# A change to a kernel

A Trainium2 kernel in raw Bass. Each change is traced through the code before it is run; then its result is given, and at the end why.

## The inputs

From the reference program:

~~~python
D_MODEL = 2048
BATCH = 1
SEQ = 256
DEPTH = 1
POOL_WINDOWS = (2, 4, 8, 16)
POOL_GROUPS = 4
POOL_WIDTH = D_MODEL // 2
POOL_GROUP_DIM = POOL_WIDTH // POOL_GROUPS
GLA_HEADS = 4
GLA_KEY_DIM = D_MODEL // 2
GLA_VALUE_DIM = D_MODEL
GLA_HEAD_K = GLA_KEY_DIM // GLA_HEADS
GLA_HEAD_V = GLA_VALUE_DIM // GLA_HEADS
GLA_GATE_RANK = 16
GLA_GATE_TAU = 16.0
GLA_CHUNK = 64
D_FF = -(-8 * D_MODEL // (3 * 256)) * 256
N_BRANCHES = 2
EPS = 1e-6
IN_SIZES = (POOL_WIDTH, GLA_KEY_DIM, GLA_KEY_DIM, GLA_VALUE_DIM, GLA_GATE_RANK, GLA_VALUE_DIM, N_BRANCHES * D_MODEL)
D_IN = sum(IN_SIZES)
DEPTH_2 = 2
MEM_TOKENS = 256
ROPE_THETA = 10000.0
Q_BLOCK = 128
MLA_HEADS = D_MODEL // 256
QK_NOPE_DIM = 128
QK_ROPE_DIM = 64
QK_HEAD_DIM = QK_NOPE_DIM + QK_ROPE_DIM
V_HEAD_DIM = 128
Q_LORA_RANK = D_MODEL // 4
KV_LORA_RANK = D_MODEL // 8
MLA_WIDTH = MLA_HEADS * V_HEAD_DIM
CONV_WIDTH = D_MODEL // 4
CONV_K = 3
MEM_HEADS = 4
MEM_HEAD_DIM = D_MODEL // 16
def setup_inputs(seed=0):
    out = dict(first_inputs(seed))
    for name, value in second_inputs(seed + 1).items():
        if name != "x":
            out[name + "_2"] = value
    return out
def setup_inputs(seed=0):
    import zlib
    import numpy as np
    out = dict(_drawn_inputs(seed))
    spreads = {}
    factors = {'b_branch_gates': 8.0,
     'q_norm_g_2': 8.0,
     'kv_norm_g_2': 8.0,
     'mem_norm_g_2': 8.0,
     'post_norm_g_2': 3.627}
    for name, (base, spread) in spreads.items():
        noise = np.random.default_rng([zlib.crc32(name.encode()), seed]).standard_normal(out[name].shape)
        drawn = base * np.exp(spread * noise) if base else spread * noise
        out[name] = __import__('jax').numpy.asarray(drawn.astype(out[name].dtype))
    for name, factor in factors.items():
        out[name] = (out[name] * factor).astype(out[name].dtype)
    return out
~~~

## The kernel

This version passes the check below. Parts that the changes do not touch are left out, as marked.

~~~python
from contextlib import ExitStack
import numpy as np
import concourse.bass as bass
from concourse import mybir
F32 = mybir.dt.float32
F32R = mybir.dt.float32r
I32 = mybir.dt.int32
ACT = mybir.ActivationFunctionType
ALU = mybir.AluOpType
AX = mybir.AxisListType
T = 256
DM = 2048
# ... lines 13 to 37 left out
def shape_constants():
# ... lines 39 to 54 left out
    for g, w in enumerate((2, 4, 8, 16)):
        for t in range(256):
            lo = max(t + 1 - w, 0)
# ... lines 58 to 67 left out
def weight_groups(a):
# ... lines 69 to 95 left out
    def down(part):
        c0, n = PARTS[part]
        rows = a["w_ffn_down"][0][c0 * 512:(c0 + n) * 512, :]
# ... lines 99 to 109 left out
    for l in range(2):
# ... lines 111 to 113 left out
        def uq(j):
            add(f"uq{l}{j}", "qlT", w_q, 384 * j, 384, range(4), ev=("a", 2))
        def ukv(j):
# ... lines 117 to 144 left out
        self.first, self.end, self.evac, self.slabs, self.slab_at = {}, {}, {}, [], []
# ... lines 146 to 180 left out
SQ = counted([*((f"h{h}", 2) for h in range(4)), ("wo0", 2), ("wo1", 2), ("wo2", 2), ("wo3", 2),
              ("r0", 8), *((f"d{c}", 2) for c in range(4)), ("r1", 8),
              *((f"{n}0", 2) for n in ("ql", "kv")), *((f"o0{c}", 2) for c in range(4)), ("r2", 8),
              *((f"{n}1", 2) for n in ("ql", "kv")), *((f"o1{c}", 2) for c in range(4))])
# ... lines 185 to 188 left out
RP = counted([("tab", 21), *(x for l in range(2) for x in ((f"kv{l}", 7), *((f"uq{l}{j}", 6) for j in range(4))))])
BETWEEN = ("mv1", "mk1")
ADDS, TURNS = (4, 6, 8, 11), 9
# ... lines 192 to 203 stand in the diff
        self.engine, self.seen = engine, {}
    def wait_ge(self, sem, value):
        if self.seen.get(id(sem), 0) < value:
            self.seen[id(sem)] = value
            self.engine.wait_ge(sem, value)
class Memory:
    pass
def buffers(nc, ctx):
    m = Memory()
    base = 1152
    def at(name, shape, off, dt=F32):
        return nc.alloc_sbuf_tensor_at(name, shape, dt, offset=base + int(off * 1024))
    def halves(name, nk, off_h, off_l):
        return at(name + "h", [128, nk, T], off_h, F32R), at(name + "l", [128, nk, T], off_l, F32R)
    RA, RB, RC = 68, 100, 132
    m.pm = [ctx.enter_context(nc.psum_tensor(f"pm{i}", [128, 2, 512], F32)) for i in range(2)]
    m.pb = {i: ctx.enter_context(nc.psum_tensor(f"pb{i}", [128, 512], F32)) for i in (4, 5, 6, 7)}
# ... lines 221 to 278 left out
    m.FST = [at(f"fst{i}", [128, 2, 512], RC + 32 + 4 * i) for i in range(2)]
    m.fT = [halves("fT0", 12, RA, RA + 12), halves("fT1", 12, RC + 40, RC + 52)]
# ... lines 281 to 285 left out
    m.yT = halves("yT", 16, RA, RA + 16)
    m.qlT = halves("qlT", 4, RA + 8, RA + 24)
    m.kvT = halves("kvT", 2, RA + 6, RA + 22)
    m.qT = [halves(f"qT{i}", 2, RC + 16 + 4 * i, RC + 18 + 4 * i) for i in range(2)]
    m.qTr = [halves(f"qTr{i}", 1, RC + 24 + 2 * i, RC + 25 + 2 * i) for i in range(2)]
    m.kT = [halves(f"kT{i}", 2, RC + 28 + 4 * i, RC + 30 + 4 * i) for i in range(2)]
    m.qmT = halves("qmT", 4, RC + 28, RC + 32)
    m.mkS = halves("mkS", 4, RC + 36, RC + 40)
    m.vt = at("vt", [128, 2, 8, 128], RC + 36)
    m.gates = [at(f"gt{i}", [128, 2, 512], RC + 44 + 4 * i) for i in range(4)]
# ... lines 296 to 301 stand in the diff
    m.rtmp = [at(f"rt{i}", [128, 2, 2, 32], 220 + 0.5 * i) for i in range(4)]
    m.cosT = at("cosT", [128, 2, 32], 222)
    m.sinT = at("sinT", [128, 2, 32], 222.25)
    m.invf = at("invf", [128, 32], 222.5)
    m.posi = at("posi", [128, 2], 222.625, I32)
    m.WO2 = at("WO2", [128, 2, DM], RC + 16)
    m.BC3 = at("BC3", [128, DM], RC + 36)
    m.uT = [at(f"uT{l}", [128, 4, T], 200 + 8 * l) for l in range(2)]
    m.cT = [at(f"cT{l}", [128, 4, T], 204 + 8 * l) for l in range(2)]
    m.acts = {"hT": m.hT, "paT": m.paT, "mixT": m.mixT, "memT": m.memT, "x2T": m.x2T, "fT0": m.fT[0], "fT1": m.fT[1],
              "xT3": m.xT3, "qlT": m.qlT, "kvT": m.kvT, "yT": m.yT}
# ... lines 313 to 320 left out
    m.three = stat(2)
# ... lines 322 to 346 left out
    return next(i for i, (_, end) in enumerate(PIECES) if k < end)
def ready(p, act, k, layer):
    if act in ("hT", "x2T", "xT3"):
        n = {"hT": 0, "x2T": 0, "xT3": 16 * (layer + 1)}[act]
# ... lines 351 to 356 left out
        return "mem_l", k // 4 + 1 if act == "memT" else {"memA": 4, "memB": 20}[act] + k + 1
    if act in ("qlT", "kvT"):
        return act[:2] + "_l", (4 if act == "qlT" else 2) * layer + k + 1
# ... lines 360 to 366 stand in the diff
    x_in = a["x"].rearrange("b (h p) d -> p (b h) d", p=128)
    def load(j):
        g, kts, _ = p.slabs[j]
        r = m.raw[j % NRAW][:, 0:len(kts) * g.n].rearrange("p (k n) -> p k n", n=g.n)
        o = 0
        for ap, n in g.cols:
            if j >= NRAW:
                w.wait_ge(s["lo"], p.split[j - NRAW])
# ... lines 375 to 381 left out
        e.dma_start(dst[:, :], src.broadcast_to([128, DM])).then_inc(s["d_bc"], 16)
    def memory_again(n):
        for c in range(4):
# ... lines 385 to 391 stand in the diff
                w.wait_ge(s["f_l"], 22)
            e.dma_start(m.memS[n][c % 2][:, :, :], a["memT"][:, 4 * c:4 * c + 4, :]).then_inc(s[f"d_m{c}"], 16)
    def across(src, sem, at0, waits):
        for a in range(4):
            for r in range(4):
                if r % 2 == 0:
                    yield at0 + 2 * a + r // 2
# ... lines 399 to 402 left out
    def background():
        yield 9
        e.dma_start(m.poolM[:, :, :, :].rearrange("p a g t -> p (a g t)"), cpool).then_inc(s["d_pm"], 16)
        yield 13
        e.dma_start(m.wpool[:, :, :], a["w_pool"][0].rearrange("g (c p) d -> p (g c) d", p=128)).then_inc(s["d_wp"], 16)
        yield 30
        e.dma_start(m.wgu[:, :], a["w_gate_up"]).then_inc(s["d_wgu"], 16)
        for c in range(2):
            e.dma_start(m.BI[c][:, :], a["b_gate"][0:1, part(c)].broadcast_to([128, 512])).then_inc(s["d_bg"], 16)
# ... lines 412 to 415 left out
        for n in range(8):
# ... lines 417 to 422 left out
            else:
# ... lines 424 to 430 left out
                w.wait_ge(s["ev_d"], p.evac[f"g{'ab'[br]}{c - 1}"])
            e.dma_start(m.BI[br][:, :], b_br[br:br + 1, part(c)].broadcast_to([128, 512])).then_inc(s[f"d_bi{br}"], 16)
        yield p.end["ya3"] + 1
        w.wait_ge(s["mm"], p.end["ya3"])
# ... lines 435 to 441 left out
        for c in range(4):
            yield 483 + 3 * c
            w.wait_ge(s["mm"], p.end["yb3"])
# ... lines 445 to 448 left out
            e.dma_start(m.X[:, :, part(c)], x_in[:, :, part(c)]).then_inc(s["d_x"], 16)
        yield p.end["d20"] + 1
        w.wait_ge(s["mm"], p.end["mv0"])
# ... lines 452 to 457 stand in the diff
            if l == 0:
                yield from memory_again(1)
    for j in range(NRAW):
# ... lines 461 to 463 left out
    e.dma_start(m.gain[:, 16:G_END], gains[:, 16:G_END]).then_inc(s["d_gain"], 16)
    e.dma_start(m.ident[:, :], cst[:, C_ID:C_ID + 128]).then_inc(s["d_id"], 16)
# ... lines 466 to 477 left out
    for half in range(2):
# ... lines 479 to 493 left out
        for half in range(2):
# ... lines 495 to 497 left out
        for half in range(2):
# ... lines 499 to 517 left out
    for half in range(2):
# ... lines 519 to 521 left out
def tensor_program(nc, s, m, p):
    e = nc.tensor
    w = Waits(e)
    pb, ident = m.pb, m.ident
    bank = {}
    def free(b):
        if b in bank:
            w.wait_ge(s[bank[b][0]], bank[b][1])
    def turn(b, j, src):
        w.wait_ge(s["d_id"], 16)
        for half in range(2):
            o = j * T + half * 128
            ins = e.transpose(pb[b][:, o:o + 128], src[half], ident[:, :])
        return ins
    def turn_pair(b, src, f0):
        for j in range(2):
            ins = turn(b, j, [src[:, half, (f0 + j) * 128:(f0 + j + 1) * 128] for half in range(2)])
        return ins
    def row_sums(at0, src, sem, value, done, stat):
# ... lines 541 to 544 left out
        for half in range(2):
            ins = e.matmul(pb[5][:, half:half + 1], src[:, half * 128:half * 128 + 128], m.ones, start=True, stop=True)
        ins.then_inc(s[done], 1)
        bank[5] = ("st_v", RS[stat])
    def pool(c):
        for i in range(2):
# ... lines 551 to 555 left out
            for f in range(2):
# ... lines 557 to 559 left out
                ins = e.matmul(pb[4 + i][:, o + 128:o + T], late, win[:, 1, 128:T], start=False, stop=True,
                               skip_group_check=True)
            ins.then_inc(s["pool_m"], 1)
        for i in range(2):
# ... lines 564 to 567 left out
            for f in range(2):
                o, cols = pb[4 + i][:, f * T:(f + 1) * T], slice(f * 128, (f + 1) * 128)
                for h in range(2):
# ... lines 571 to 573 left out
                    ins = e.matmul(o, wh[:, cols], dl, start=False, stop=(h == 1))
# ... lines 575 to 587 left out
    def head(h):
        V, E = m.HV[h], m.E
        at0 = p.end[f"v{h}"]
# ... lines 591 to 594 left out
        for half in range(2):
            for ft in range(2):
                c0, o = h * 256 + ft * 128, half * 256 + ft * 128
                ins = e.matmul(pb[4][:, o:o + 128], m.la[:, half, c0:c0 + 128], m.cM[:, half * 128:half * 128 + 128],
                               start=True, stop=True)
        ins.then_inc(s["sc_m"], 1)
        bank[4] = ("g_c", 2 * h + 1)
        for i in range(2):
# ... lines 603 to 605 left out
            for j in range(4):
                for ft in range(2):
                    ins = e.matmul(pb[4 + i][:, j * 128:j * 128 + 128], E[:, 4 * i + j, 0, ft, :], E[:, 4 * i + j, 1, ft, :],
# ... lines 609 to 614 left out
        for half, of in ((0, ((0, 0),)), (1, ((2, 0), (1, 1)))):
            for i, (block, rows) in enumerate(of):
                for n, (x, y) in enumerate(((0, 0), (0, 1), (1, 0))):
                    ins = e.matmul(pb[4 + half][:, :], m.ATS[x][:, block, :], V[y][:, rows, :], start=(i == 0 and n == 0),
                                   stop=(block < 2 and n == 2))
            ins.then_inc(s["av_m"], 1)
        bank[4], bank[5] = ("on_d", 2 * h + 1), ("on_d", 2 * h + 2)
# ... lines 622 to 644 left out
    def lat_turns(l, name, n, at0):
        S = m.S2[S2_OF[name]]
# ... lines 647 to 654 left out
    def attention(l, r, which):
        idx = 2 * (6 * l + r)
        if which == 0:
# ... lines 658 to 660 left out
            if r < 2:
# ... lines 662 to 664 left out
                for ln in range(2):
                    h = 2 * r + ln
                    for qh in range(2):
# ... lines 668 to 670 left out
                        ins = e.matmul(o, m.qmT[1][:, h, qs], m.mkS[0][:, h, :], start=False, stop=True)
                    ins.then_inc(s["sc"], 1)
            else:
# ... lines 674 to 678 left out
                for ln in range(2):
                    for qh in range(2):
# ... lines 681 to 685 left out
                        ins = e.matmul(o, m.qTr[j][ln][:, 0, qs], m.kpeT[1][:, 0, :], start=False, stop=True)
                    ins.then_inc(s["sc"], 1)
        if which == 1:
            for ln in range(2):
                free(6 + ln)
                w.wait_ge(s["ex"], 2 * (idx + ln) + 2)
                for kk in range(2):
                    ins = turn(6 + ln, kk, [m.P[ln][:, qh, kk * 128:kk * 128 + 128] for qh in range(2)])
                ins.then_inc(s["pt_t"], 1)
                bank[6 + ln] = ("pt_c", idx + ln + 1)
        if which == 2:
            for ln in range(2):
                h = 2 * r + ln if r < 2 else 2 * (r - 2) + ln
                w.wait_ge(s["pt_c"], idx + ln + 1)
                for qh in range(2):
                    for kk in range(2):
                        v = m.mv[l][:, kk, h * 128:h * 128 + 128] if r < 2 else m.vt[:, kk, h, :]
                        ins = e.matmul(pb[4 + ln][:, qh * 128:qh * 128 + 128], m.PT[ln][:, kk, qh * 128:qh * 128 + 128], v,
# ... lines 704 to 728 stand in the diff
        yield from lat_turns(l, "kv", 1, L + 39)
        yield L + 41
        free(7)
        w.wait_ge(s["rp"], RP[f"kv{l}"])
        turn(7, 0, [m.kpd[:, half, :] for half in range(2)]).then_inc(s["kp_t"], 1)
        bank[7] = ("kp_l", l + 1)
        for i in range(2):
            yield L + 50 + 2 * i
            free(6 + i)
            w.wait_ge(s["ev_a"], p.evac[f"qm{l}"])
            turn_pair(6 + i, m.S2[S2_OF["qm"]], 2 * i).then_inc(s["qm_t"], 1)
            bank[6 + i] = ("qm_l", 2 * l + i + 1)
        for r in range(2):
# ... lines 742 to 767 stand in the diff
            w.wait_ge(s["ev_d"], p.evac[f"xi{l}"])
            turn_pair(6 + i, m.S2[0], 2 * i).then_inc(s["u_t"], 1)
            bank[6 + i] = ("u_c", 2 * l + i + 1)
        for i in range(2):
            yield L + 186 + i
            free(6 + i)
            w.wait_ge(s["ev_d"], p.evac[f"gb{l}_"])
            turn_pair(6 + i, m.gates[2], 2 * i).then_inc(s["gb_t"], 1)
            bank[6 + i] = ("gbm", 2 * l + i + 1)
# ... lines 777 to 798 left out
    for i, g in enumerate(p.groups):
# ... lines 800 to 803 left out
        for k in g.kts:
# ... lines 805 to 808 left out
            if k == g.kts[0] and i >= 2:
                before = p.groups[i - 2]
# ... lines 811 to 826 left out
            at0 = (n - p.slabs[j][2]) * g.n
            c = slice(at0, at0 + g.n)
            first, last = k == g.kts[0], k == g.kts[-1]
            if g.swap:
# ... lines 831 to 834 left out
                ins = e.matmul(o, hs, al[:, kk, :], start=False, stop=last)
            elif n == 0:
                for x, y, sem in ((ah, h, "hi"), (al, h, "hT_l"), (ah, l, "lo")):
                    w.wait_ge(s[sem], 1)
                    for half in range(2):
                        ins = e.matmul(acc[:, half, :], x[:, 0, half * 128:half * 128 + 128], y[:, c], start=(sem == "hi"),
                                       stop=False)
            elif g.name.startswith("ukv"):
# ... lines 843 to 848 left out
                for half in range(2):
# ... lines 850 to 852 left out
                    ins = e.matmul(o, al[:, kk, t], h[:, c], start=False, stop=last, skip_group_check=True)
            else:
                for half in range(1 if g.name == LAST else 2):
# ... lines 856 to 859 left out
                    ins = e.matmul(o, al[:, kk, t], h[:, c], start=False, stop=last)
# ... lines 861 to 876 left out
def scalar_program(nc, s, m, xT, lead, p):
# ... lines 878 to 894 left out
    def view(b, n=2):
        return m.pb[b][:, 0:n * T].rearrange("p (n t) -> p n t", t=T)
# ... lines 897 to 902 left out
        for half in range(2):
# ... lines 904 to 911 left out
    def high_gain(b, dst, k0, gname, g0, sem):
        w.wait_ge(s["d_gain"], 16)
        for j in range(2):
            e.activation(dst[:, k0 + j, :], view(b)[:, j, :], ACT.Copy, scale=m.gcol(gname, g0 + j)).then_inc(s[sem], 1)
    def taken(i, name, dst, func=ACT.Copy, scale=None, n=512):
        acc = m.pm[p.groups.index(p.g[name]) % 2]
        w.wait_ge(s["mm"], p.end[name])
        for half in range(2):
            e.activation(dst[:, half, 0:n], acc[:, half, 0:n], func, scale=m.rs[scale][:, half:half + 1]
                         ).then_inc(s["ev_a"], 1)
    def out_squares(name, key, c):
        acc = m.pm[p.groups.index(p.g[name]) % 2]
        w.wait_ge(s["mm"], p.end[name])
        for half in range(2):
            squares(acc[:, half, :], m.ssq[key][:, half * 4 + c:half * 4 + c + 1])
    def out_last(name, dst):
        acc = m.pm[p.groups.index(p.g[name]) % 2]
        for half in range(2):
            e.activation(dst[:, half, part(3)], acc[:, half, :], ACT.Copy).then_inc(s["ev_a"], 1)
    def attention(l, r, which):
        idx = 2 * (6 * l + r)
        if which == 0:
            for ln in range(2):
                nb, ls = m.lane[ln][1], m.lane[ln][2]
# ... lines 936 to 973 stand in the diff
        w.wait_ge(s["mm"], p.end[name])
        w.wait_ge(s["sc"], 12 * l + 4)
        w.wait_ge(s["pv"], 12 * l + 4)
        if j >= 2:
            w.wait_ge(s["sc"], 12 * l + 2 * j + 2)
        e.activation(m.vt[:, :, 2 * j:2 * j + 2, :], acc[:, 1, :].rearrange("p (a h d) -> p a h d", a=2, h=2), ACT.Copy
                     ).then_inc(s["uk_c"], 1)
        e.activation(m.kT[j % 2][0][:, :, :], acc[:, 0, :].rearrange("p (n t) -> p n t", n=2), ACT.Copy
                     ).then_inc(s["uk_c"], 1)
    def gate_taken(l, g):
        w.wait_ge(s["rstd"], RS[f"r{l + 1}"])
        if l:
            w.wait_ge(s["ys"], 24)
            w.wait_ge(s["gb_t"], 2)
            w.wait_ge(s["mk_t"], 4)
        taken(0, f"gt{l}{g}", m.gates[g], ACT.Silu, f"r{l + 1}")
    def memory_high(n, c):
        yield p.first[MEM_FROM[n]] + MEM_SPLITS[n][c]
        if n:
            w.wait_ge(s["ys"], 24)
            w.wait_ge(s["gb_t"], 2)
        else:
            w.wait_ge(s["mm"], p.end["d23"])
# ... lines 997 to 1000 left out
    def residual_high(r, i, b, gname, over):
        w.wait_ge(s["xt_t"], 8 * r + i + 1)
        w.wait_ge(s["mm"], p.end[over])
# ... lines 1004 to 1006 left out
        for half in range(2):
            squares(m.X[:, half, part(c)], m.ssq[f"r{r}"][:, half * 4 + c:half * 4 + c + 1])
    def layer(l):
        L = p.first[f"ql{l}"]
# ... lines 1011 to 1019 left out
        if l:
            for i in range(2):
                yield L + 10 + 2 * i
                w.wait_ge(s["mem_l"], 36)
                w.wait_ge(s["mk_t"], 2 + i + 1)
                e.activation(m.mkT[1][:, 2 * i:2 * i + 2, :], view(6 + i), ACT.Copy).then_inc(s["mk_c"], 1)
        yield p.end[f"ql{l}"]
        w.wait_ge(s["mem_l"], 20 + 16 * l)
# ... lines 1028 to 1034 stand in the diff
            squares(m.S2[0][:, half, :], m.ssq[f"ql{l}"][:, half:half + 1])
        for i in range(2):
            yield L + 20 + i
            w.wait_ge(s["ql_t"], 2 * l + i + 1)
            high_gain(6 + i, m.qlT[0], 2 * i, f"q{l}", 2 * i, "ql_h")
        yield p.end[f"kv{l}"]
        taken(0, f"kv{l}", m.S2[1], scale=f"r{r}", n=320)
        for half in range(2):
            w.wait_ge(s["ev_a"], p.evac[f"kv{l}"])
            squares(m.S2[1][:, half, 0:256], m.ssq[f"kv{l}"][:, half:half + 1])
        yield L + 37
        w.wait_ge(s["rstd"], RS[f"kv{l}"])
        for half in range(2):
            e.activation(m.S2[1][:, half, 0:256], m.S2[1][:, half, 0:256], ACT.Copy, scale=m.rs[f"kv{l}"][:, half:half + 1]
                         ).then_inc(s["kv_s"], 1)
        yield L + 40
        w.wait_ge(s["kv_t"], l + 1)
        high_gain(6, m.kvT[0], 0, f"kv{l}", 0, "kv_h")
        w.wait_ge(s["mk_c"], 2 * l + 2)
        e.activation(m.mkS[0][:, :, :], m.mkT[l][:, :, :], ACT.Copy).then_inc(s["mk_h"], 1)
# ... lines 1055 to 1058 left out
        e.activation(m.kpeT[0][:, :, :], view(7, 1), ACT.Copy).then_inc(s["kp_c"], 1)
        yield p.end[f"qm{l}"]
        w.wait_ge(s["ql_t"], 2 * l + 2)
        w.wait_ge(s["sq"], SQ[f"ql{l}"])
        taken(0, f"qm{l}", m.S2[0], scale=f"r{r}")
        for i in range(2):
            yield L + 51 + 2 * i
            w.wait_ge(s["qm_t"], 2 * l + i + 1)
            e.activation(m.qmT[0][:, 2 * i:2 * i + 2, :], view(6 + i), ACT.Copy).then_inc(s["qm_c"], 1)
        yield L + ROUNDS[0][0] + 2
        attention(l, 0, 0)
        yield p.end[f"gt{l}3"]
# ... lines 1071 to 1095 stand in the diff
            if rr < 4:
                yield p.end[f"gt{l}{rr - 1}"]
# ... lines 1098 to 1120 stand in the diff
            w.wait_ge(s["pv"], 12 * l + 4)
            e.activation(m.uT[l][:, 2 * i:2 * i + 2, :], view(6 + i), ACT.Copy).then_inc(s["u_c"], 1)
        for i in range(2):
            yield L + 187 + i
            w.wait_ge(s["mm"], p.end[f"uq{l}3"])
            w.wait_ge(s["gbm"], 2 * l + i + 1)
            e.activation(m.yT[0][:, 8 + 2 * i:10 + 2 * i, :], m.cT[l][:, 2 * i:2 * i + 2, :], ACT.Copy
                         ).then_inc(s["c_h"], 1)
# ... lines 1129 to 1138 left out
        else:
# ... lines 1140 to 1142 left out
            w.wait_ge(s["mm"], p.end[LAST])
# ... lines 1144 to 1340 left out
def vector_program(nc, s, m, p):
# ... lines 1342 to 1344 left out
    def view(b, n=2):
        return m.pb[b][:, 0:n * T].rearrange("p (n t) -> p n t", t=T)
    def turn(src, at0, sem, written, value):
        yield at0
        w.wait_ge(s[written], value)
        for row in range(4):
            of = src[32 * row:32 * row + 32, :, :].rearrange("p h (k r c) -> p h k r c", r=4, c=32)
            for r in range(4):
                if r % 2 == 0:
                    yield at0 + 2 * row + r // 2
                to = m.turned[32 * r:32 * r + 32, :, :].rearrange("p k (h a t) -> p h k a t", h=2, a=4)
                ins = e.transpose(to[:, :, :, row, :], of[:, :, :, r, :])
        ins.then_inc(s[sem], 1)
# ... lines 1358 to 1360 left out
    def low_across(h):
        w.wait_ge(s["d_gain"], 16)
        for k in range(4):
            w.wait_ge(s["oT_h"], 4 * h + k + 1)
            for half in range(2):
                hi, lo = (x[:, k, half * 128:half * 128 + 128].rearrange("p (a t) -> p a t", a=4) for x in m.oT[h])
                ins = e.scalar_tensor_tensor(lo, m.across[:, :, k, half, :], m.gcol("gla", k), hi.bitcast(F32), ALU.mult,
# ... lines 1368 to 1373 left out
    def low(b, dst, k0, n, after, value, sem):
        w.wait_ge(s[after], value)
        e.tensor_tensor(dst[1][:, k0:k0 + n, :], view(b, n), dst[0][:, k0:k0 + n, :].bitcast(F32), ALU.subtract
                        ).then_inc(s[sem], 1)
# ... lines 1378 to 1383 left out
    def variance(name, width, squares, four=True):
# ... lines 1385 to 1417 left out
        for half in range(2):
            e.tensor_tensor(dst[:, half, part(c)], acc[:, half, :], bc[:, part(c)], ALU.mult).then_inc(s["ev_d"], 1)
    def add(r, tag, src, cs):
        for half in range(2):
# ... lines 1422 to 1431 left out
        for half in range(2):
# ... lines 1433 to 1445 left out
    def residual(l, tag, src, before):
        r, F = l + 1, p.first[BETWEEN[l]]
        for c in range(4):
# ... lines 1449 to 1453 left out
            w.wait_ge(s[before[0]], before[1])
# ... lines 1455 to 1461 left out
        variance(f"r{r}", DM, SQ[f"r{r}"])
    def memory_low(n, c):
        yield p.first[MEM_FROM[n]] + MEM_SPLITS[n][c] + 1
# ... lines 1465 to 1471 stand in the diff
            w.wait_ge(s["mem_h"], 16 * n + 4 + 4 * c + k + 1)
            e.scalar_tensor_tensor(piece[1][:, c % 2 * 4 + k, :], m.memS[n][c % 2][:, k, :], m.gcol("mem1", 4 * c + k),
                                   piece[0][:, c % 2 * 4 + k, :].bitcast(F32), ALU.mult, ALU.subtract
                                   ).then_inc(s["mem_l"], 1)
    def rope(src, dst, heads, first):
# ... lines 1477 to 1483 left out
        w.wait_ge(s["rp"], first)
        e.tensor_tensor(v[0], x1, cb, ALU.mult).then_inc(s["rp"], 1)
        e.tensor_tensor(v[1], x2, sb, ALU.mult).then_inc(s["rp"], 1)
        e.tensor_tensor(v[2], x2, cb, ALU.mult).then_inc(s["rp"], 1)
        e.tensor_tensor(v[3], x1, sb, ALU.mult).then_inc(s["rp"], 1)
        w.wait_ge(s["rp"], first + 2)
        e.tensor_tensor(d1, v[0], v[1], ALU.subtract).then_inc(s["rp"], 1)
        w.wait_ge(s["rp"], first + 4)
        e.tensor_tensor(d2, v[2], v[3], ALU.add).then_inc(s["rp"], 1)
    def rope_tables():
# ... lines 1494 to 1500 left out
        ql, mk = m.rtmp[0][:, 1, :, :], m.rtmp[1][:, 1, :, :]
# ... lines 1502 to 1525 left out
    def attention(l, r, which):
        idx = 2 * (6 * l + r)
        scale = 128.0 ** -0.5 if r < 2 else 192.0 ** -0.5
        for ln in range(2):
            n = idx + ln
            mx, nb, ls, rl = m.lane[ln]
            if which == 0:
                w.wait_ge(s["sc"], n + 1)
# ... lines 1534 to 1537 left out
            if which == 1:
                w.wait_ge(s["ex"], 2 * n + 2)
                e.reciprocal(rl, ls).then_inc(s["rl"], 1)
            if which == 2:
                w.wait_ge(s["pt_t"], n + 1)
                e.tensor_copy(m.PT[ln][:, :, :], m.pb[6 + ln][:, :].rearrange("p (k t) -> p k t", k=2)
                              ).then_inc(s["pt_c"], 1)
            if which == 3:
                h = 2 * r + ln if r < 2 else 2 * (r - 2) + ln
                g = 3 if r < 2 else h // 4
                w.wait_ge(s["pv"], n + 1)
                w.wait_ge(s["rl"], n + 1)
                w.wait_ge(s["ev_a"], p.evac[f"gt{l}{g}"])
                for qh in range(2):
# ... lines 1552 to 1576 stand in the diff
        variance(f"ql{l}", 512, SQ[f"ql{l}"], False)
        for i in range(2):
            yield L + 20 + i
            low_gain(6 + i, m.qlT, 2 * i, f"q{l}", 2 * i, "ql_h", 4 * l + 2 * i + 2, "ql_l")
        yield p.end[f"kv{l}"]
        variance(f"kv{l}", 256, SQ[f"kv{l}"], False)
        kp = m.S2[1][:, :, 256:320].rearrange("p h (o d) -> p h o d", o=1)
        kd = m.kpd[:, :, 0:64].rearrange("p h (o d) -> p h o d", o=1)
        w.wait_ge(s["ev_a"], p.evac[f"kv{l}"])
        if l:
            w.wait_ge(s["sc"], 12)
        rope((kp[:, :, :, 0:32], kp[:, :, :, 32:64]), (kd[:, :, :, 0:32], kd[:, :, :, 32:64]), 1, RP[f"kv{l}"] - 7)
        w.wait_ge(s["rp"], RP[f"kv{l}"] - 1)
        e.tensor_copy(m.kpd[:, :, 64:128], m.kpd[:, :, 0:64]).then_inc(s["rp"], 1)
        yield L + 40
        low_gain(6, m.kvT, 0, f"kv{l}", 0, "kv_h", 2 * l + 2, "kv_l")
        w.wait_ge(s["mk_h"], l + 1)
        e.tensor_tensor(m.mkS[1][:, :, :], m.mkT[l][:, :, :], m.mkS[0][:, :, :].bitcast(F32), ALU.subtract
                        ).then_inc(s["mk_l"], 1)
        yield L + 42
        low(7, m.kpeT, 0, 1, "kp_c", l + 1, "kp_l")
        for i in range(2):
            yield L + 51 + 2 * i
            low(6 + i, m.qmT, 2 * i, 2, "qm_c", 2 * l + i + 1, "qm_l")
        for r in range(6):
# ... lines 1602 to 1619 stand in the diff
            if r == 5:
                yield p.end[f"xi{l}"]
                acc = banks(f"xi{l}")
                w.wait_ge(s["mm"], p.end[f"xi{l}"])
                w.wait_ge(s["ev_a"], p.evac[f"gc{l}"])
# ... lines 1625 to 1646 stand in the diff
            n = 20 * l + 5 * ft
            c0, c1, c2 = (m.gcol(f"conv{l}", 4 * i + ft) for i in range(3))
            u, v = m.uT[l][:, ft, :], m.cT[l][:, ft, :]
            w.wait_ge(s["u_c"], 2 * l + 2)
            e.tensor_scalar(v, u, c1, None, ALU.mult).then_inc(s["cv_d"], 1)
            w.wait_ge(s["cv_d"], n + 1)
            before, after = (strided(m.uT[l], ft * T + o, (d, 2), (1, 127)) for o, d in ((1, 127), (0, 129)))
            of_before, of_after = (strided(m.cT[l], ft * T + o, (d, 2), (1, 127)) for o, d in ((0, 129), (1, 127)))
            e.scalar_tensor_tensor(of_before, before, c0, of_before, ALU.mult, ALU.add).then_inc(s["cv_d"], 1)
            w.wait_ge(s["cv_d"], n + 2)
            e.scalar_tensor_tensor(of_after, after, c2, of_after, ALU.mult, ALU.add).then_inc(s["cv_d"], 1)
            w.wait_ge(s["cv_d"], n + 3)
            e.scalar_tensor_tensor(v[:, 0:1], u[:, 128:129], c2, v[:, 0:1], ALU.mult, ALU.add).then_inc(s["cv_d"], 1)
            e.scalar_tensor_tensor(v[:, 128:129], u[:, 0:1], c0, v[:, 128:129], ALU.mult, ALU.add).then_inc(s["cv_d"], 1)
        yield p.end[f"gb{l}_"]
        acc = banks(f"gb{l}_")
        w.wait_ge(s["mm"], p.end[f"gb{l}_"])
        w.wait_ge(s["ev_a"], p.evac[f"gt{l}2"])
        for half in range(2):
            e.scalar_tensor_tensor(m.gates[2][:, half, :], acc[:, half, :], m.rs[f"r{l + 1}"][:, half:half + 1],
                                   m.gates[2][:, half, :], ALU.mult, ALU.mult).then_inc(s["ev_d"], 1)
        for i in range(2):
            yield L + 187 + i
            cv = m.cT[l][:, 2 * i:2 * i + 2, :]
            w.wait_ge(s["gb_t"], 2 * l + i + 1)
            w.wait_ge(s["cv_d"], 20 * l + 20)
            e.tensor_tensor(cv, view(6 + i), cv, ALU.mult).then_inc(s["gbm"], 1)
# ... lines 1674 to 1701 left out
    def head(h):
        at0 = p.end[f"v{h}"]
        E, AT, G = m.E, m.AT, m.G
# ... lines 1705 to 1709 left out
        for half in range(2):
# ... lines 1711 to 1713 left out
        for n, (l, mm) in enumerate(WORKED):
# ... lines 1715 to 1734 left out
        for n, (l, mm) in enumerate(WORKED):
# ... lines 1736 to 1768 left out
        for half in range(2):
# ... lines 1770 to 1784 left out
        for half in range(2):
# ... lines 1786 to 1809 left out
    def decay():
        for i in range(4):
# ... lines 1812 to 1816 left out
            lo, tm = m.la[:, half, part(c)], m.latmp[:, i, :]
# ... lines 1818 to 1824 left out
        for i in range(4):
            yield DECAY[3] + 6 + i
            lo = m.la[:, i // 2, part(i % 2)]
            w.wait_ge(s["la_a"], 4 + i + 1)
            e.tensor_tensor(lo, lo, m.latmp[:, i, :], ALU.subtract).then_inc(s["la_d"], 1)
    def background():
# ... lines 1831 to 1920 left out
        for q, (c0, n) in enumerate(PARTS):
            for c in range(c0, c0 + n):
                yield p.end[f"fu{c}"]
                acc, S = banks(f"fu{c}"), m.FST[c % 2]
# ... lines 1925 to 1976 left out
            e.tensor_tensor(l[:, 0:n], r[:, 0:n], h[:, 0:n].bitcast(F32), ALU.subtract).then_inc(s["lo"], 1)
# ... lines 1978 to 2040 left out
~~~

## The check

Each version is built for the chip and then run in the instruction-level simulator with its race detector on. The run must end, and the outputs must be finite and agree with the reference within bounds. A version can fail by a data race, a semaphore race, a deadlock, NaN or inf, wrong values, a read of memory that it has not written, or a refusal by the build. The simulator fills memory that was never written with NaN and refuses most reads of bytes that still belong to an earlier tile.

## Change 1, to the kernel above

~~~diff
--- before.py
+++ after.py
@@ -192,12 +192,11 @@
 MEM_FROM, MEM_LOADS, MEM_SPLITS = ("d30", "o00"), ((-16, -15, 6, 10), (4, 5, 14, 20)), ((1, 5, 12, 16), (8, 12, 20, 26))
 ROUNDS = ((56, 60, 63, 69), (70, 74, 77, 81), (96, 100, 103, 107), (118, 122, 125, 129), (140, 144, 147, 151),
           (158, 162, 165, 169))
-UQ_N, UQ_R = (71, 91, 113, 135), (79, 95, 117, 139)
-S2_OF = {"ql": 0, "kv": 1, "qm": 0, "uq0": 1, "uq1": 0, "uq2": 0, "uq3": 0, "gc": 0}
+S2_OF = {"ql": 0, "kv": 1, "qm": 0, "uq0": 0, "uq1": 0, "uq2": 0, "uq3": 0, "gc": 0}
 SEMAPHORES = """mm hi lo ev_a ev_d nh sq st_r st_v rstd scl sq0 warm xsq xrd xss msq mrd mss hT_h hT_l pool_m wp_h wp_l dT_h dT paT_h paT_l gu g_h la_m la_d la_a zq zo d_zq d_zo
 qk_c sc_m g_c sd sc_e e_m lev_m dg v_h at_d a_h av_m on_d oT_h oT_l sig mix_d mx_r mix_t mix_h mix_l mem_h mem_l rp rp_a xr xt_t
 xt_h xt_l mk_t mk_c f_t f_h f_l fs_d sc mx ex rl pt_t pt_c pv ys yt_t y_h y_l ql_t ql_h ql_l kv_t kv_h kv_l kp_t kp_c qm_t
-qm_c qm_l mk_h mk_l kp_l uq_t uq_c uq_l uqr_t uqr_c uqr_l kv_s uk_c u_t u_c cv_d gb_t gbm c_h c_l half d_id d_t0 d_t1 d_t2 d_t3 d_t4 d_t5 d_t6 d_gain d_pm d_wp d_wgu d_bg
+qm_c qm_l mk_h mk_l kp_l uz uzr d_uq uq_c uq_l uqr_c uqr_l kv_s uk_c u_t u_c cv_d gb_t gbm c_h c_l half d_id d_t0 d_t1 d_t2 d_t3 d_t4 d_t5 d_t6 d_gain d_pm d_wp d_wgu d_bg
 d_cm d_bi0 d_bi1 d_bc d_pos d_m0 d_m1 d_m2 d_m3 d_x d_out""".split() + [f"raw{i}" for i in range(NRAW)]
 class Waits:
     def __init__(self, engine):
@@ -296,6 +295,10 @@
     m.S2 = [at(f"s2{i}", [128, 2, 512], RC + 60 + 4 * i) for i in range(2)]
     m.P = [at("P0", [128, 2, T], 4.5), at("P1", [128, 2, T], 6.5)]
     m.PT = [at("PT0", [128, 2, T], 8.5), at("PT1", [128, 2, T], 216)]
+    m.PP = at("PP", [128, 2, 2, T], 4.5)
+    m.yR = at("yR", [128, 2, T], 2.5)
+    m.uqZ = at("uqZ", [128, 4, 3, 2, 32], RC + 64)
+    m.uqR = [at(f"uqR{l}", [128, 4, 3, 2, 32], (208, 200)[l]) for l in range(2)]
     m.kpeT = halves("kpeT", 1, 10.5, 218)
     m.kpd = at("kpd", [128, 2, 128], 218)
     m.rope_o = at("rope_o", [128, 2, 128], 219)
@@ -360,7 +363,7 @@
     if k in (8, 9, 10, 11):
         return "c_l", 2 * layer + (k - 8) // 2 + 1
     r, ln = ((k - 12) // 2, k % 2) if k >= 12 else (2 + k // 2, k % 2)
-    return "y_l", 12 * layer + 2 * r + ln + 1
+    return "y_l", 7 * layer + r + 1 + (r == 5 and ln)
 def sync_program(nc, s, m, a, cst, cpool, gains, out, p):
     e = nc.sync
     w = Waits(e)
@@ -385,7 +388,8 @@
             yield p.first[MEM_FROM[n]] + MEM_LOADS[n][c]
             if n:
                 w.wait_ge(s["mm"], p.end["mv1"])
-                w.wait_ge(s["yt_t"], 12)
+                w.wait_ge(s["uqr_l"], 8)
+                w.wait_ge(s["yt_t"], 7)
             if c >= 2:
                 w.wait_ge(s["mem_l"], 16 * n + 4 + 4 * (c - 1))
             elif n == 0 and c == 1:
@@ -452,6 +456,17 @@
         spread(m.BC2, a["norm_ffn_post"])
         yield from memory_again(0)
         for l in range(2):
+            for j in range(4):
+                for n in range(16):
+                    if n % 2 == 0:
+                        yield p.end[f"uq{l}{j}"] + 5 + n // 2
+                    w.wait_ge(s["uz"], 4 * l + j + 1)
+                    w.wait_ge(s["uzr"], 4 * l + j + 1)
+                    w.wait_ge(s["uq_l"], 4 * l + j)
+                    w.wait_ge(s["uqr_l"], 2 * (4 * l + j))
+                    a_, c = n // 4, n % 4
+                    e.dma_start(m.uqR[l][32 * c:32 * c + 32, a_, :, :, :], m.uqZ[32 * a_:32 * a_ + 32, c, :, :, :]
+                                ).then_inc(s["d_uq"], 16)
             yield p.first[f"ql{l}"] + ROUNDS[5][2] + 2
             w.wait_ge(s["pv"], 12 * l + 12)
             spread(m.BC3, a["post_norm_g_2"][l:l + 1, :])
@@ -704,25 +719,12 @@
                                        start=(kk == 0), stop=(kk == 1))
                 ins.then_inc(s["pv"], 1)
                 bank[4 + ln] = ("ys", 2 * (idx + ln) + 2)
-        if which == 3:
+        if which == 3 and r == 5:
             for ln in range(2):
                 free(6 + ln)
                 w.wait_ge(s["ys"], 2 * (idx + ln) + 2)
                 turn(6 + ln, 0, [m.P[ln][:, qh, 0:128] for qh in range(2)]).then_inc(s["yt_t"], 1)
-                bank[6 + ln] = ("y_l", idx + ln + 1)
-    def uq_turn(l, j):
-        S = m.S2[S2_OF[f"uq{j}"]]
-        free(6)
-        w.wait_ge(s["ev_a"], p.evac[f"uq{l}{j}"])
-        for f in range(2):
-            ins = turn(6, f, [S[:, half, f * 192:f * 192 + 128] for half in range(2)])
-        ins.then_inc(s["uq_t"], 1)
-        bank[6] = ("uq_l", 4 * l + j + 1)
-    def uqr_turn(l, j):
-        free(7)
-        w.wait_ge(s["rp"], RP[f"uq{l}{j}"])
-        turn(7, 0, [m.rope_o[:, half, :] for half in range(2)]).then_inc(s["uqr_t"], 1)
-        bank[7] = ("uqr_l", 2 * (4 * l + j + 1))
+                bank[6 + ln] = ("y_l", 7 * l + r + ln + 1)
     def layer(l):
         L = p.first[f"ql{l}"]
         yield from lat_turns(l, "ql", 2, L + 19)
@@ -742,26 +744,10 @@
             for which in range(4):
                 yield L + ROUNDS[r][which]
                 attention(l, r, which)
-                if r == 1 and which == 0:
-                    yield L + UQ_N[0]
-                    uq_turn(l, 0)
-                if r == 1 and which == 2:
-                    yield L + UQ_R[0]
-                    uqr_turn(l, 0)
-        yield L + UQ_N[1]
-        uq_turn(l, 1)
-        yield L + UQ_R[1]
-        uqr_turn(l, 1)
         for r in range(2, 6):
             for which in range(4):
                 yield L + ROUNDS[r][which]
                 attention(l, r, which)
-            if r < 4:
-                yield L + UQ_N[r]
-                uq_turn(l, r)
-            if r < 4:
-                yield L + UQ_R[r]
-                uqr_turn(l, r)
         for i in range(2):
             yield L + 171 + 2 * i
             free(6 + i)
@@ -936,38 +922,38 @@
                 scale = 128.0 ** -0.5 if r < 2 else 192.0 ** -0.5
                 w.wait_ge(s["mx"], 2 * (idx + ln) + 2)
                 if idx:
-                    w.wait_ge(s["yt_t"], idx + ln - 1)
+                    w.wait_ge(s["yt_t"], 7 * l + r if r else 7 * l - 1 + ln)
                 for qh in range(2):
                     e.activation(m.P[ln][:, qh, :], m.pb[4 + ln][:, qh * T:qh * T + T], ACT.Exp, bias=nb[:, qh:qh + 1],
                                  scale=scale, accum_out=ls[:, qh:qh + 1]).then_inc(s["ex"], 1)
-        if which == 1:
+        if which == 1 and r < 5:
+            k = 12 + 2 * r if r < 2 else 2 * (r - 2)
+            w.wait_ge(s["yt_t"], 7 * l + r + 1)
+            e.activation(m.yT[0][:, k:k + 2, :], m.yR[:, :, :], ACT.Copy).then_inc(s["y_h"], 1)
+        elif which == 1:
             for ln in range(2):
-                k = 12 + 2 * r + ln if r < 2 else 2 * (r - 2) + ln
-                if k in (6, 7):
-                    w.wait_ge(s["mm"], p.end[f"ukv{l}3"])
-                w.wait_ge(s["yt_t"], idx + ln + 1)
-                e.activation(m.yT[0][:, k:k + 1, :], view(6 + ln, 1), ACT.Copy).then_inc(s["y_h"], 1)
+                w.wait_ge(s["mm"], p.end[f"ukv{l}3"])
+                w.wait_ge(s["yt_t"], 7 * l + r + ln + 1)
+                e.activation(m.yT[0][:, 6 + ln:7 + ln, :], view(6 + ln, 1), ACT.Copy).then_inc(s["y_h"], 1)
     def uq_taken(l, j):
         key = f"uq{j}"
-        before = {"uq0": ("kv_t", l + 1), "uq1": ("qm_t", 2 * l + 2), "uq2": ("uq_t", 4 * l + 2),
-                  "uq3": ("uq_t", 4 * l + 3)}[key]
-        roped = {"uq0": f"kv{l}", "uq1": f"kv{l}", "uq2": f"uq{l}1", "uq3": f"uq{l}2"}[key]
+        before = ("uz", 4 * l + j) if j else ("qm_t", 2 * l + 2)
+        roped = f"uq{l}{j - 1}" if j else f"kv{l}"
         w.wait_ge(s["rstd"], RS[f"ql{l}"])
         w.wait_ge(s[before[0]], before[1])
         w.wait_ge(s["rp"], RP[roped])
         taken(0, f"uq{l}{j}", m.S2[S2_OF[key]], scale=f"ql{l}", n=384)
     def uq_copy(l, j):
-        w.wait_ge(s["uq_t"], 4 * l + j + 1)
+        w.wait_ge(s["d_uq"], 256 * (4 * l + j + 1))
         if j >= 2:
             w.wait_ge(s["sc"], 12 * l + 2 * j + 2)
-        e.activation(m.qT[j % 2][0][:, :, :], view(6), ACT.Copy).then_inc(s["uq_c"], 1)
+        e.activation(m.qT[j % 2][0][:, :, :].rearrange("p f (h a t) -> p f h a t", h=2, a=4),
+                     m.uqR[l][:, :, 0:2, :, :].rearrange("p a f h t -> p f h a t"), ACT.Copy).then_inc(s["uq_c"], 1)
     def uqr_copy(l, j):
-        w.wait_ge(s["uqr_t"], 4 * l + j + 1)
-        if j >= 2:
-            w.wait_ge(s["sc"], 12 * l + 2 * j + 2)
         for ln in range(2):
             rows = slice(64 * ln, 64 * ln + 64)
-            e.activation(m.qTr[j % 2][ln][rows, 0, :], m.pb[7][rows, 0:T], ACT.Copy).then_inc(s["uqr_c"], 1)
+            e.activation(m.qTr[j % 2][ln][rows, 0, :].rearrange("p (h a t) -> p h a t", h=2, a=4),
+                         m.uqR[l][rows, :, 2, :, :].rearrange("p a h t -> p h a t"), ACT.Copy).then_inc(s["uqr_c"], 1)
     def ukv_taken(l, j):
         name = f"ukv{l}{j}"
         acc = m.pm[p.groups.index(p.g[name]) % 2]
@@ -1028,7 +1014,7 @@
         w.wait_ge(s["rstd"], RS[f"r{r}"])
         if l:
             w.wait_ge(s["u_t"], 2)
-            w.wait_ge(s["uq_t"], 4)
+            w.wait_ge(s["uz"], 4)
         taken(0, f"ql{l}", m.S2[0], scale=f"r{r}")
         for half in range(2):
             w.wait_ge(s["ev_a"], p.evac[f"ql{l}"])
@@ -1071,25 +1057,20 @@
         gate_taken(l, 3)
         yield p.end[f"uq{l}0"]
         uq_taken(l, 0)
-        yield L + ROUNDS[0][3] + 1
+        yield L + ROUNDS[0][2] + 7
         attention(l, 0, 1)
         yield L + ROUNDS[1][0] + 2
         attention(l, 1, 0)
-        uq_copy(l, 0)
-        yield L + UQ_R[0] + 1
-        uqr_copy(l, 0)
-        yield L + ROUNDS[1][3] + 1
+        yield L + ROUNDS[1][2] + 7
         attention(l, 1, 1)
         yield p.end[f"gt{l}0"]
         gate_taken(l, 0)
         yield p.end[f"uq{l}1"]
         uq_taken(l, 1)
+        uq_copy(l, 0)
+        uqr_copy(l, 0)
         yield p.end[f"ukv{l}0"]
         ukv_taken(l, 0)
-        yield L + UQ_N[1] + 1
-        uq_copy(l, 1)
-        yield L + UQ_R[1] + 1
-        uqr_copy(l, 1)
         for rr in range(2, 6):
             yield L + ROUNDS[rr][0] + 2
             attention(l, rr, 0)
@@ -1098,23 +1079,21 @@
                 gate_taken(l, rr - 1)
             if rr == 4:
                 yield p.end[f"gc{l}"]
-                w.wait_ge(s["uq_t"], 4 * l + 4)
+                w.wait_ge(s["uz"], 4 * l + 4)
                 w.wait_ge(s["rp"], RP[f"uq{l}3"])
                 taken(0, f"gc{l}", m.S2[0], scale=f"r{r}")
-            yield L + ROUNDS[rr][3] + 1
+            yield L + ROUNDS[rr][2] + 7 if rr < 5 else L + ROUNDS[rr][3] + 1
             attention(l, rr, 1)
             if rr < 4:
                 yield p.end[f"uq{l}{rr}"]
                 uq_taken(l, rr)
             if rr < 5:
+                yield p.end[f"uq{l}{rr - 1}"] + 20
+                uq_copy(l, rr - 1)
+                uqr_copy(l, rr - 1)
+            if rr < 5:
                 yield p.end[f"ukv{l}{rr - 1}"]
                 ukv_taken(l, rr - 1)
-            if rr < 4:
-                yield L + UQ_N[rr] + 1
-                uq_copy(l, rr)
-            if rr < 4:
-                yield L + UQ_R[rr] + 1
-                uqr_copy(l, rr)
         for i in range(2):
             yield L + 172 + 2 * i
             w.wait_ge(s["u_t"], 2 * l + i + 1)
@@ -1465,7 +1444,7 @@
         piece = (m.memA, m.memB)[n][c // 2]
         if n:
             w.wait_ge(s["u_t"], 2)
-            w.wait_ge(s["uq_t"], 4)
+            w.wait_ge(s["uz"], 4)
             w.wait_ge(s["c_h"], 2)
             w.wait_ge(s["c_l"], 2)
         for k in range(4):
@@ -1552,25 +1531,51 @@
                     e.scalar_tensor_tensor(m.P[ln][:, qh, 0:128], m.pb[4 + ln][:, qh * 128:qh * 128 + 128], rl[:, qh:qh + 1],
                                            m.gates[g][:, qh, (h % 4) * 128:(h % 4) * 128 + 128], ALU.mult, ALU.mult
                                            ).then_inc(s["ys"], 1)
-            if which == 4:
-                k = 12 + 2 * r + ln if r < 2 else 2 * (r - 2) + ln
-                low(6 + ln, m.yT, k, 1, "y_h", n + 1, "y_l")
+            if which == 4 and r == 5:
+                low(6 + ln, m.yT, 6 + ln, 1, "y_h", 7 * l + r + ln + 1, "y_l")
+        if which == 4 and r < 5:
+            k = 12 + 2 * r if r < 2 else 2 * (r - 2)
+            w.wait_ge(s["y_h"], 7 * l + r + 1)
+            e.tensor_tensor(m.yT[1][:, k:k + 2, :], m.yR[:, :, :], m.yT[0][:, k:k + 2, :].bitcast(F32), ALU.subtract
+                            ).then_inc(s["y_l"], 1)
+    def results_turned(l, r, at0):
+        yield at0
+        w.wait_ge(s["ys"], 2 * (2 * (6 * l + r) + 2))
+        for a in range(4):
+            yield at0 + a
+            for c in range(4):
+                ins = e.transpose(m.yR[32 * c:32 * c + 32, :, :].rearrange("p n (h a t) -> p n h a t", h=2, a=4)[:, :, :, a, :],
+                                  m.PP[32 * a:32 * a + 32, :, :, 32 * c:32 * c + 32])
+        ins.then_inc(s["yt_t"], 1)
     def uq_low(l, j):
-        low(6, m.qT[j % 2], 0, 2, "uq_c", 4 * l + j + 1, "uq_l")
+        q = m.qT[j % 2]
+        w.wait_ge(s["uq_c"], 4 * l + j + 1)
+        hi, lo = (x[:, :, :].rearrange("p f (h a t) -> p f h a t", h=2, a=4) for x in q)
+        e.tensor_tensor(lo, m.uqR[l][:, :, 0:2, :, :].rearrange("p a f h t -> p f h a t"), hi.bitcast(F32), ALU.subtract
+                        ).then_inc(s["uq_l"], 1)
     def uqr_low(l, j):
         for ln in range(2):
             rows, other = slice(64 * ln, 64 * ln + 64), slice(64 - 64 * ln, 128 - 64 * ln)
             q = m.qTr[j % 2][ln]
             w.wait_ge(s["uqr_c"], 2 * (4 * l + j) + ln + 1)
-            e.tensor_tensor(q[other, 0, :], m.pb[7][rows, 0:T], q[rows, 0, :].bitcast(F32), ALU.subtract
+            lo, hi = (q[x, 0, :].rearrange("p (h a t) -> p h a t", h=2, a=4) for x in (other, rows))
+            e.tensor_tensor(lo, m.uqR[l][rows, :, 2, :, :].rearrange("p a h t -> p h a t"), hi.bitcast(F32), ALU.subtract
                             ).then_inc(s["uqr_l"], 1)
     def uq_rope(l, j):
         S = m.S2[S2_OF[f"uq{j}"]][:, :, 0:384].rearrange("p a (h d) -> p a h d", h=2)
         O = m.rope_o[:, :, :].rearrange("p a (h d) -> p a h d", h=2)
         w.wait_ge(s["ev_a"], p.evac[f"uq{l}{j}"])
+        w.wait_ge(s["kv_t"], l + 1)
         if l or j:
-            w.wait_ge(s["uqr_t"], 4 * l + j)
+            w.wait_ge(s["d_uq"], 256 * (4 * l + j))
+            w.wait_ge(s["uzr"], 4 * l + j)
+        e.transpose(m.uqZ[:, :, 0:2, :, :].rearrange("p r f h t -> p f h r t"),
+                    m.S2[0][:, :, 0:384].rearrange("p h (f d) -> p f h d", f=2)[:, :, :, 0:128]
+                    .rearrange("p f h (r c) -> p f h r c", c=32)).then_inc(s["uz"], 1)
         rope((S[:, :, :, 128:160], S[:, :, :, 160:192]), (O[:, :, :, 0:32], O[:, :, :, 32:64]), 2, RP[f"uq{l}{j}"] - 6)
+        w.wait_ge(s["rp"], RP[f"uq{l}{j}"])
+        e.transpose(m.uqZ[:, :, 2, :, :].rearrange("p r h t -> p h r t"),
+                    m.rope_o[:, :, :].rearrange("p h (r c) -> p h r c", c=32)).then_inc(s["uzr"], 1)
     def layer(l):
         L = p.first[f"ql{l}"]
         yield p.end[f"ql{l}"]
@@ -1602,18 +1607,14 @@
             one, two, three, four = (L + x for x in ROUNDS[r])
             yield one + 1
             attention(l, r, 0)
-            if r == 1:
-                yield L + UQ_N[0] + 1
-                uq_low(l, 0)
             yield one + 4
             attention(l, r, 1)
             yield two + 1
             attention(l, r, 2)
             yield three + 2
             attention(l, r, 3)
-            if r == 1:
-                yield L + UQ_R[0] + 1
-                uqr_low(l, 0)
+            if r < 5:
+                yield from results_turned(l, r, three + 2)
             if r == 0:
                 yield p.end[f"uq{l}0"]
                 uq_rope(l, 0)
@@ -1625,22 +1626,21 @@
                 for half in range(2):
                     e.scalar_tensor_tensor(m.S2[0][:, half, :], acc[:, half, :], m.rs[f"r{l + 1}"][:, half:half + 1],
                                            m.S2[0][:, half, :], ALU.mult, ALU.mult).then_inc(s["ev_d"], 1)
-            yield four + 1
+            yield three + 8 if r < 5 else four + 1
             attention(l, r, 4)
             if 1 <= r <= 3:
                 yield p.end[f"uq{l}{r}"]
                 uq_rope(l, r)
-                yield L + UQ_N[r] + 1
-                uq_low(l, r)
+            if 1 <= r <= 4:
+                yield p.end[f"uq{l}{r - 1}"] + 22
+                uq_low(l, r - 1)
+                uqr_low(l, r - 1)
             if 1 <= r <= 4:
                 yield p.end[f"ukv{l}{r - 1}"] + 1
                 w.wait_ge(s["uk_c"], 2 * (4 * l + r))
                 k, acc = m.kT[(r - 1) % 2], banks(f"ukv{l}{r - 1}")
                 e.tensor_tensor(k[1][:, :, :], acc[:, 0, :].rearrange("p (n t) -> p n t", n=2), k[0][:, :, :].bitcast(F32),
                                 ALU.subtract).then_inc(s["ev_d"], 1)
-            if 1 <= r <= 3:
-                yield L + UQ_R[r] + 1
-                uqr_low(l, r)
         for ft in range(4):
             if ft % 2 == 0:
                 yield L + 175 + ft
~~~

### Trace

1. Hunks in order.
 - Constants: `UQ_N`/`UQ_R` go; `S2_OF["uq0"]` becomes 0; `uq_t`, `uqr_t` become `uz`, `uzr`, `d_uq`.
 - Buffers: `PP`, `yR`, `uqZ`, `uqR[0..1]` are added.
 - `ready`: `y_l` is counted 7 per layer.
 - Sync: the memory load waits `uqr_l` 8 and `yt_t` 7; 16 DMAs per (l, j) go `uqZ` to `uqR`.
 - Tensor: the y turn stays only for r=5; the uq turns on banks 6 and 7 go.
 - Scalar: P guard, `yR` copy, `uq_taken`, `uq_copy`, `uqr_copy` and their places change.
 - Vector: `results_turned`, `uq_low`, `uqr_low`, `uq_rope`, `attention` part 4 and their places change.

2. Bytes, relative to the base. `P0` is 4.5 to 6.5 KiB and `P1` 6.5 to 8.5. `PP` is 2·2·256·4 = 4096 bytes, 4.5 to 8.5, so `PP[:, ln]` is exactly `P[ln]`. `yR` takes 2048 bytes, 2.5 to 4.5. Its neighbours below are in left-out lines, so nothing is settled there. `uqZ` at 132+64 = 196 takes 4·3·2·32·4 = 3072 bytes, to 199: inside `S2[1]` (196 to 200). `uqR[0]` is 208 to 211, inside `uT[1]`; `uqR[1]` is 200 to 203, inside `uT[0]`.

3. Is the uq layout right? The first transpose gives `uqZ[32a+i, r, f, h, t]` = `S2[0][32a+t, h, 192f+32r+i]`, since both sides list blocks in order f, h, r. The DMA puts `uqZ[32a_.., c]` in `uqR[32c.., a_]`. Hence `uqR[32c+i, a, f, h, t]` is feature 32c+i of token 128h+32a+t, and `uq_copy` places it at h, a, t within `qT`. The rope part sits in slot 2 likewise; rows 64ln to 64ln+63 are head ln. All four c and four a are sent, so no byte of `uqR` is unwritten.

4. Are the operands legal? The transpose input has free steps f 192, h 512, r 32, c 1; r and c join into 128 contiguous. The output has f 64, h 32, r 192, t 1; f and h join into step 32, count 4. Both reduce to three free dimensions, as does the `uqR` pattern in `uq_low`. The Trainium skill's VectorE page allows 32×32 block transposes in SBUF. `uqr_low` now has two SBUF inputs, both on `rows`, so they start in one quadrant; only the output is on `other`. Whether the builder joins dimensions itself is not printed.

5. Does `uqZ` overwrite live kv data? `uq_rope` waits `kv_t` l+1, so the tensor turns of `S2[1]` are finished. The kv rope read columns 256:320 on Vector, and its own waits reached `RP[kv]`-1, past those reads. The scalar squares and scaling precede `kv_s`, hence `kv_t`. In layer 1, `taken(kv1)` writes `S2[1]`; Scalar has by then passed `uq_copy(0,3)`, which waited `d_uq` 1024. Closed.

6. `uqZ` reuse: j=0, l=0 needs no wait. For j=1, `uq_rope` waits `d_uq` 256 and `uzr` 1. For l=1, j=3 it waits 1792 and 7. `rope_o` is protected by the same `uzr`. `S2[0]`: `uq_taken(1)` waits `uz` 1 and `RP["uq00"]`, covering the transpose and rope reads; for j=0 it waits `qm_t` 2l+2; `gc` waits `uz` 4l+4 and `RP[uq3]`.

7. Can `d_uq` be met early? Sixteen DMAs of 16 give 256 per group. The next group needs the next `uz`, which Vector issues only after the full 256·(4l+j). Each wait is for a full group total. `uqR` reuse: sync waits `uq_l` 4l+j and `uqr_l` 2(4l+j), and those follow the scalar copies through `uq_c` and `uqr_c`.

8. `uqR[1]` over `uT[0]`: the sync wait `uz` 5 comes from Vector after it waited `cv_d` 20, so layer 0's convolution is over. `uT[1]` over `uqR[0]`: its scalar write comes after layer 1's `u_t`, long after `uqr_l` 8. Memory staging waits `uqr_l` 8 directly; the memory high and low parts follow Scalar's `d_uq` 1024 wait and Vector's `uq_c` wait. `memS` addresses are left out.

9. Y path, counts. `yt_t`, `y_h` and `y_l` each rise once for r=0..4 and twice for r=5: 7 per layer. Layer 0: r=0 gives 1, r=4 gives 5, r=5 gives 6 and 7. Layer 1: r=0 gives 8, the end 14. `ready` gives 7·layer+r+1, plus 1 for r=5, ln=1. The exp guard is `7*l + r` for r≥1 (previous turn); for l=1, r=0 it is 6 then 7, the two last tensor turns. `yt_t` is raised by two engines, but Tensor's sixth waits on `ys` values Vector produces after its fifth turn, and layer 1's first turn waits on `ys` that depends on `pv` after Tensor's turns.

10. Y path, data. `yR[32c+i, n, h, a, t]` = `PP[32a+t, n, h, 32c+i]`, the old transpose. `ys` 2·(idx+2) covers all four writes of both lanes. `yR` overwritten by the next round: Vector passed `y_h` for the scalar reader, and its own `y_l` subtraction precedes later `ys` instructions whose completion it waits on. k is 12, 14, 0, 2, 4; r=5 writes 6 and 7 over `kvT`, and there the `ukv{l}3` wait remains.

11. Banks. The removed turns took bank owners `uq_l`, `uqr_l` and, for r<5, `y_l`. For r<5 nobody else now reads 6 and 7 after `pt_c`, which is the remaining owner and what `free` waits on. Banks 4 and 5 keep `ys`.

12. Is there a cycle? Vector, r=0: parts 0 to 3, turn, `uq_rope(0)`, part 4. Scalar: `uq_taken(0)`, part 1 of round 0, both parts of round 1, `uq_taken(1)`, copies of 0. `uq_rope(0)` needs `uq_taken(0)`, issued first. Vector r=1: `uq_rope(1)` needs `d_uq` 256, from sync after `uz` and `uzr` 1; then `uq_low(0)` needs `uq_c` 1, after Scalar's `uq_taken(1)`. At rr=4 the copy of 3 needs `sc` 12l+8, the scores of r=3. Sync for j needs lows of j-1, which Vector runs in round j, before `uq_rope(j+1)`. No loop results. Sync could stall weight loads behind `uz`; group places and the ring depth are left out, but the loads run ahead and the waits sit after `p.end[uq]+5`.

13. Weighing: no printed line gives a fault. The riskiest new access is the DMA read of `uqZ` inside `S2[1]`, closed by `w.wait_ge(s["d_uq"], 256 * (4 * l + j))` before reuse and by `kv_t` before the first write. Remaining doubt lies in unseen addresses around `yR` and in sync stalls. The forecast is a pass.

Verdict before the run: it passes the check (chance of passing: 77 in 100).

### Result

The version read memory that it had not written, or went out of bounds.

~~~text
RuntimeError: Attempt to read data for sbuf tensor PP_214 (id: 171) accessed memory that's potentially conflicting with
  - P0_210 (line 214, 
~~~

## Trying a fix

The message refuses a read of `PP`, whose bytes still belong to `P0`; after `(line 214, ` it is cut. `P0` spans 4.5 to 6.5 KiB, `P1` 6.5 to 8.5, and the added `PP` 4.5 to 8.5, each its own tensor. `attention` part 3 writes the gated results through `m.P[ln]`, then `results_turned` transposes them from `m.PP`, which nothing printed writes. Equal addresses and the `ys` wait order the accesses, but do not make `PP` the owner. The added `m.PP` line sets this off. The repair has to give writers and readers one tensor: allocate `PP` once and make `m.P` its two slices, so every printed `m.P` access follows. `uqZ`, `uqR` and `yR` are each written through the name that is read.

~~~diff
--- before.py
+++ after.py
@@ -294,7 +294,7 @@
     m.gates = [at(f"gt{i}", [128, 2, 512], RC + 44 + 4 * i) for i in range(4)]
     m.S2 = [at(f"s2{i}", [128, 2, 512], RC + 60 + 4 * i) for i in range(2)]
-    m.P = [at("P0", [128, 2, T], 4.5), at("P1", [128, 2, T], 6.5)]
+    m.PP = at("PP", [128, 2, 2, T], 4.5)
+    m.P = [m.PP[:, i, :, :] for i in range(2)]
     m.PT = [at("PT0", [128, 2, T], 8.5), at("PT1", [128, 2, T], 216)]
-    m.PP = at("PP", [128, 2, 2, T], 4.5)
     m.yR = at("yR", [128, 2, T], 2.5)
     m.uqZ = at("uqZ", [128, 4, 3, 2, 32], RC + 64)
~~~

Exp, the gated products, the tensor turns and `results_turned` now name one tensor, so the refused read meets bytes written as `PP`. Addresses and counts stay as they were; `m.P[ln]` keeps its shape of 128 by 2 by 256, and slicing a slice is already done elsewhere. The first fault came at an early read of the new path, so a later one may be hidden: the `uqZ` transfers, the neighbours of `yR`, or a sync stall. A pass is still likelier. Chance of passing: 68 in 100.

The patched version passed the check.

The run confirms that one allocation satisfies the check, and that the check finds no fault behind the refusal; the patched version was not run on a chip. The patch only quiets the check: addresses, instructions and waits stay as they were. It gives up no overlap and no part of the change.

## Why change 1 failed

The deciding rule is the check's own: most reads of bytes that still belong to an earlier tile are refused, this one included, however well they are ordered. Before the change the tensor turns read `m.P[ln][:, qh, 0:128]`, the name under which the results were written, so ownership held. By the code, a chip would read the same finished bytes under either name, so only the checker objects (not run).

The trace in hindsight. Step 2 stopped too early. Its "so `PP[:, ln]` is exactly `P[ln]`" is true of the addresses, but the step took that as enough and did not ask whether a write under one allocated name may be read under another.

Step 10 left out the same question. It traced `PP[32a+t, n, h, 32c+i]` and counted `ys` without asking which name had written the bytes. Its count is right: 2·(idx+2) is 4 for the first round. Timing was not the fault.

Step 13 was false where it said "no printed line gives a fault": the allocations and the read in `results_turned` are printed. It also placed the remaining doubt in unseen addresses and sync stalls, and ranked `uqZ` inside `S2[1]` as the riskiest access. There the transposes write and the DMAs read under the one name `uqZ`, so ownership is sound. The counts in steps 7 and 9 recount correctly, and the patched version passed with them unchanged.

To carry over. When a change adds a second allocation over the bytes of an existing buffer, list for each read the name under which those bytes were last written. Equal addresses and correct semaphores do not satisfy this simulator for most reads if the read and the last write of its bytes name separate allocations. The overlap alone is not refused: `uqZ` lies inside `S2[1]`, and the patched version passed.
